# A change to a kernel

A Trainium2 kernel in raw Bass. Each change is traced through the code before it is run; then its result is given, and at the end why.

## The inputs

From the reference program:

~~~python
D_MODEL = 1024
BATCH = 1
SEQ = 128
DEPTH = 2
DEC_BATCH = 1
DEC_SEQ = 256
PAST_LEN = 128
GRID_W = 64
N_MIXERS = 2
N_MLSTM_LAYERS = (DEPTH + 1) // 2
N_ATTN_LAYERS = DEPTH // 2
EPS = 1e-6
M_HEADS = 4
M_DQK = D_MODEL // (2 * M_HEADS)
M_DV = D_MODEL // M_HEADS
M_CHUNK = 128
M_CONV_W = 3
M_QK_DIM = 2 * M_HEADS * M_DQK
M_V_DIM = M_HEADS * M_DV
M_IN_DIM = M_QK_DIM + M_V_DIM + M_V_DIM + 4 * M_HEADS
M_F_BIAS_LO = 3.0
M_F_BIAS_HI = 6.0
A_HEADS = 16
A_KV_HEADS = 4
A_HEAD_DIM = D_MODEL // A_HEADS
A_ROPE_AXIS = A_HEAD_DIM // 2
ROPE_THETA = 10000.0
Q_BLOCK = 128
A_QKV_DIM = (A_HEADS + 2 * A_KV_HEADS) * A_HEAD_DIM
P_HEADS = 8
P_NKEYS = 128
P_NEXPERTS = P_NKEYS * P_NKEYS
P_DKEY = 256
P_TOPK = 16
P_TOKEN_BLOCK = 128
kernel_name = 'hybrid_mlstm_gqa_peer_diffusion_step'
~~~

The reference program's inputs, by name, type and shape:

~~~text
x_prompt: float32 [1, 128, 1024]
x_sample: float32 [1, 256, 1024]
state_mlstm_C: float32 [1, 1, 2, 4, 128, 256]
state_mlstm_n: float32 [1, 1, 2, 4, 128]
state_mlstm_m: float32 [1, 1, 2, 4]
cache_attn_k: float32 [1, 1, 4, 128, 64]
cache_attn_v: float32 [1, 1, 4, 128, 64]
c: float32 [1, 1024]
c_ctx: float32 [1024]
ada_w: float32 [2, 1024, 6144]
ada_b: float32 [2, 6144]
norm_g: float32 [2, 2, 1024]
final_g: float32 [1024]
mlstm_w_in: float32 [1, 1024, 3088]
mlstm_conv_w: float32 [1, 3, 1024]
mlstm_conv_b: float32 [1, 1024]
mlstm_gate_b: float32 [1, 16]
mlstm_head_g: float32 [1, 1024]
mlstm_w_out: float32 [1, 1024, 1024]
attn_w_qkv: float32 [1, 1024, 1536]
attn_q_g: float32 [1, 64]
attn_k_g: float32 [1, 64]
attn_w_out: float32 [1, 1024, 1024]
peer_w_q: float32 [2, 1024, 2048]
peer_subkeys: float32 [2, 8, 2, 128, 128]
peer_u: float32 [2, 16384, 1024]
peer_v: float32 [2, 16384, 1024]
~~~

## The kernel

This version passes the check below. Parts that the changes do not touch are left out, as marked.

~~~python
import concourse.bass as bass
from concourse import mybir
from contextlib import ExitStack
import numpy as np
F32 = mybir.dt.float32
U32 = mybir.dt.uint32
ALU = mybir.AluOpType
ACT = mybir.ActivationFunctionType
AX = mybir.AxisListType
P = 128
D = 1024
KC = D // P
EPS = 1e-6
DEPTH = 2
MH, DQK, DV = 4, 128, 256
KSCALE = DQK ** -0.5
AH, AKV, HD = 16, 4, 64
ASCALE = HD ** -0.5
QKV = (AH + 2 * AKV) * HD
PH, NKEYS, TOPK = 8, 128, 16
NSETS = 2 * PH
EXPERTS = NKEYS * NKEYS
SLOTS = PH * TOPK
GS = 2
GROUPS = SLOTS // GS
QUARTERS = 4
QH = PH // QUARTERS
RING = 6
WC = 256
WRING = 3
BANKS = 6
NEG = -1.0e30
SIDE_PLACES = [(0, 1, 3, 4, 5), (1, 3, 5), (1, 3, 5), (0, 1, 3, 4, 5), (1, 3, 5), (1, 3, 5)]
BLOCKS = {"P": [0], "S": [1, 2]}
COND = [0, 1, 1]
# ... lines 36 to 42 left out
NSMALL = _at
def plan():
    def norm(l, w, g):
        for b in BLOCKS[g]:
            yield ("NORM", l, w, b)
            yield ("NT", l, w, b)
    def mlstm(g):
# ... lines 50 to 56 left out
        for d in range(2):
            order = list(range(nb))[::1 - 2 * d]
            for n, b in enumerate(order):
                yield ("MLA", g, d, b)
                yield ("MLB", g, d, b)
                if g == "P" or n < nb - 1:
                    yield ("MLC", g, d, b)
        yield ("MLN", g)
# ... lines 65 to 67 left out
    def attention(g):
        nb = len(BLOCKS[g])
        yield from norm(1, 0, g)
        yield from (("AQKV", g, h) for h in range(3))
        if g == "S":
            yield ("AC", g)
        yield from (("AN", g, b) for b in range(nb))
        yield from (("AT", g, b) for b in range(nb))
        yield from (("AS", g, b, kv) for b in range(nb) for kv in range(AKV))
        yield ("T2", 1, g)
        yield from (("OUT", 1, g, h) for h in range(2))
    def choice(l, g, b, quarters, queries):
        for q in quarters:
            if queries:
                yield ("PQ", l, g, q)
            yield from ((k, l, g, b, q) for k in ("PS", "PT", "PC", "PG"))
    def cost(s):
        both = "S" in s
        return {"MLQK": 13, "MLV": 13, "MLO": 13, "OUT": 13, "PQ": 13, "AQKV": 13, "AS": 11, "MOD": 10}.get(s[0], 0) / (2 - both) \
            or {"MLA": 8, "MLG": 8, "MLN": 10, "PS": 4, "PC": 5, "PG": 7, "PT": 5, "AN": 12, "CONV": 6, "NT": 4}.get(s[0], 6)
    def spread(l, b, steps):
        steps = list(steps)
        total = sum(cost(s) for s in steps)
        done = spent = 0
        chosen = QUARTERS - sum(s[0] == "PG" and (s[1], BLOCKS[s[2]][s[3]]) == (l, b) for s in steps)
        for s in steps:
            upto = min(int((GROUPS - 4) * spent / total), chosen * GROUPS // QUARTERS)
            if upto > done:
                yield ("GROUPS", l, b, done, upto)
                done = upto
            yield s
            spent += cost(s)
            chosen += s[0] == "PG" and (s[1], BLOCKS[s[2]][s[3]]) == (l, b)
        yield ("GATE", l, b)
        yield ("GROUPS", l, b, done, GROUPS)
        yield ("FIN", l, b)
    yield ("INIT",)
    yield from (("MOD", 0, q) for q in range(2))
    context = list(mlstm("P"))
    for s in context:
        if s == ("MLB", "P", 0, 0):
            yield ("MOD", 0, 2)
        if s == ("MLC", "P", 0, 0):
            yield ("MOD", 0, 3)
        if s == ("MLB", "P", 1, 0):
            yield ("MOD", 0, 4)
        if s == ("MLC", "P", 1, 0):
            yield ("MOD", 0, 5)
        yield s
    yield from norm(0, 1, "P")
    for q in range(QUARTERS):
        yield ("PQ", 0, "P", q)
        yield ("PS", 0, "P", 0, q)
        if q == 0:
            yield from ((k, 0, "P", 0, 0) for k in ("PT", "PC", "PG"))
    rest = [(k, 0, "P", 0, q) for q in range(1, QUARTERS) for k in ("PT", "PC", "PG")]
    first, others, every = range(1), range(1, QUARTERS), range(QUARTERS)
    yield from spread(0, 0, [*rest, *mlstm("S"), *norm(0, 1, "S"), *choice(0, "S", 0, first, True)])
    yield from spread(0, 1, [*choice(0, "S", 0, others, True), *choice(0, "S", 1, every, False),
                             *(("MOD", 1, q) for q in range(6))])
    yield from spread(0, 2, [*attention("P"), *norm(1, 1, "P"), *choice(1, "P", 0, every, True)])
    yield from spread(1, 0, [*attention("S"), *norm(1, 1, "S"), *choice(1, "S", 0, first, True)])
    yield from spread(1, 1, [*choice(1, "S", 0, others, True), *choice(1, "S", 1, every, False), ("FG",), ("YOUT", 0)])
    yield from spread(1, 2, [("YOUT", 1)])
    yield ("YOUT", 2)
PLAN = list(plan())
def in_order(who):
    late = {"P": (), "A": ("NT", "MLQK", "MLV", "MLO", "AQKV", "PQ", "OUT", "T2", "PS"),
            "D": ("NT", "MLQK", "MLV", "MLO", "AQKV", "PQ", "OUT", "T2", "PS", "MOD")}[who]
    order, i = [], 0
    while i < len(PLAN):
        if PLAN[i][0] in late and PLAN[i + 1][0] == "GROUPS":
            order += [i + 1, i]
            i += 2
        else:
            order.append(i)
            i += 1
    return order
def psum_tiles(s):
    k = s[0]
    nb = len(BLOCKS[s[1]]) if len(s) > 1 and s[1] in ("P", "S") else 0
    if k == "MOD":
        return "AADADADD"
    if k == "NT":
        return "AD"
    if k == "MLQK":
        return "AAAA"
    if k in ("MLV", "MLO", "AQKV"):
        return "A" * (2 * nb)
    if k == "MLG":
        return "DD"
    if k == "MLA":
        return "DDA"
    if k == "MLB":
        return "AD" * MH if s[1] == "S" else "D" * MH
    if k == "MLC":
        return "D" * (1 + MH)
    if k == "T2":
        return "A" * (2 * len(BLOCKS[s[2]]) + 2)
    if k == "OUT":
        return "D" * (2 * len(BLOCKS[s[2]]))
    if k == "PQ":
        return "AAAA"
    if k == "PS":
        return "D" if s[4] else "DAA"
    if k == "AC":
        return "A"
    if k == "AT":
        return "AAA"
    if k == "AS":
        return "AAAADDDDD"
    if k in ("GATE", "FG"):
        return "AA"
    return ""
MOD_ROWS, MOD_COLUMNS = (0, 1, 3, 5), (2, 4, 6, 7)
def weight_tiles(s, A):
    k = s[0]
    def cols(w, first, n, per):
        w = w.rearrange("(k p) n -> p k n", p=P)
        return [(w[:, :, (first + j) * WC:(first + j + 1) * WC], per * (j + 1) - 1) for j in range(n)]
    if k == "MOD":
        w = A["ada_w"][s[1]].rearrange("(p k) n -> p k n", p=P)
        return [(w[:, :, (4 * s[2] + j) * WC:(4 * s[2] + j + 1) * WC], MOD_ROWS[j]) for j in range(4)]
    if k == "MLQK":
        return cols(A["mlstm_w_in"][0], 2 * s[2], 2, 2)
    if k == "MLV":
        return cols(A["mlstm_w_in"][0], 4 + 2 * s[2], 2, len(BLOCKS[s[1]]))
    if k == "MLO":
        return cols(A["mlstm_w_in"][0], 8 + 2 * s[2], 2, len(BLOCKS[s[1]]))
    if k == "AQKV":
        return cols(A["attn_w_qkv"][0], 2 * s[2], 2, len(BLOCKS[s[1]]))
    if k == "OUT":
        w = A["mlstm_w_out"] if s[1] == 0 else A["attn_w_out"]
        return cols(w[0], 2 * s[3], 2, len(BLOCKS[s[2]]))
    if k == "PQ":
        return cols(A["peer_w_q"][s[1]], 2 * s[3], 2, 2)
    if k == "PS":
        n = 2 * QH * NKEYS
        return [(A["subkeys"][s[1], :, s[4] * n:(s[4] + 1) * n], 0)]
    return []
def weight_loads(A):
    loads, turns, free_at, tiles = [], {}, {}, 0
    early = True
    for s in PLAN:
        for src, last in weight_tiles(s, A):
            n = len(loads)
            place = n % (WRING + RING * GS) if early else n % WRING
            turns[place] = turns.get(place, 0) + 1
            loads.append((src, place, turns[place], free_at.get(place, 0)))
            free_at[place] = tiles + last + 1
        tiles += len(psum_tiles(s))
        early = early and s[0] != "PS"
    return loads
ACT_ENDS = ("INIT", "CONV")
IDLE = {"P": ("INIT", "NORM", "CONV", "MLN", "PT", "PC", "PG", "AN", "FIN", "YOUT"), "A": ("PT", "PC", "OUT", "FIN"),
        "D": ("INIT", "MLQK", "PQ", "AQKV", "T2", "AC", "GATE", "FG")}
def dve_ends(s):
    return s[0] in ("MLV", "MLG", "MLB", "MLN", "MLO", "OUT", "PT", "PC", "PG", "AN", "FIN", "YOUT", "NORM") \
        or (s[0] == "MOD" and s[2] in (1, 4))
def needed(i, who):
    s = PLAN[i]
    def after(*kinds):
        return max(j for j in range(i) if PLAN[j][0] in kinds) + 1
    if s[0] in ("MLQK", "MLV", "MLG", "PQ", "AQKV"):
        return after("NT")
    if s[0] == "MOD":
        return after("INIT")
    if s[0] == "MLO" and who == "P":
        return after("NT")
    if s[0] == "OUT" and who == "P":
        return after("T2")
    if s[0] == "PS" and who != "D":
        return after("PQ")
    if s[0] == "AS" and who == "P":
        return after("AT")
    return i
def has_side(order, ring):
    return ring in SIDE_PLACES[order]
def side_sums(n):
    return sum(has_side(g // GROUPS, g % RING) for g in range(n))
def trunk(nc, A, O):
    ctx = ExitStack()
    with ctx:
        def sb(name, shape, dt=F32):
            return ctx.enter_context(nc.sbuf_tensor(name, shape, dt))
        def sem(name):
            return ctx.enter_context(nc.semaphore(name))
        rows = sb("rows", [P, RING * GS, 2 * D])
        wt = sb("wt", [P, WRING, KC * WC])
        x = sb("x", [P, 3, D])
        xb = sb("xb", [P, 2, D])
        hT = sb("hT", [P, KC, 2 * P])
        small = sb("small", [P, NSMALL])
        diag = sb("diag", [P, RING * GS, P])
        eidx = sb("eidx", [P, 3, SLOTS], U32)
        gate = sb("gate", [P, 3, SLOTS])
        act_in = sb("act_in", [P, RING, GS])
        act_out = sb("act_out", [P, RING, GS])
        wv = sb("wv", [P, RING, GS])
        cs = sb("cs", [P, KC, 32])
        side = sb("side", [P, D])
        modT = sb("modT", [P, DEPTH, 48, 2])
        gain = sb("gain", [P, DEPTH, 2, KC, 2])
        mod_rows = sb("mod_rows", [P, 2, WC])
        st = sb("st", [P, 256])
        ARENA = 8220
        arena = sb("arena", [P, ARENA])
        def cst(name):
            a, n = SMALL[name]
            return small[:, a:a + n]
# ... lines 278 to 284 left out
        def area(at, *shape):
            n = 1
            for v in shape:
                n *= v
            assert at + n <= ARENA, (at, shape)
            a = arena[:, at:at + n]
            if len(shape) == 2:
                a = a.rearrange("p (a b) -> p a b", b=shape[1])
            if len(shape) == 3:
                a = a.rearrange("p (a b c) -> p a b c", b=shape[1], c=shape[2])
            return a, at + n
# ... lines 296 to 302 left out
        W = xn[:, 0:512].rearrange("p (h n) -> p h n", n=P)
        WT = xn[:, 512:1024].rearrange("p (h n) -> p h n", n=P)
        Nn = sb("Nn", [P, MH, DV + 1])
        Nflat = Nn[:].rearrange("p a b -> p (a b)")
        gbc = Nflat[:, 0:D]
        final_gain = hT[:].rearrange("p a b -> p (a b)")[:, 0:D]
        qkv, at = area(D, 2, QKV)
        qTa, at = area(at, AH // 2, 2 * P)
        kTa, at = area(at, AKV, 3 * P)
        kdup, at = area(at, AKV, 2, HD)
        vc = xn[:, 3 * 2 * P:D].rearrange("p (v n) -> p v n", n=HD)
        sq20 = area(D + 2 * QKV, 20 * HD)[0]
        prA = [hT[:].rearrange("p a b -> p (a b)")[:, i * 3 * P:(i + 1) * 3 * P] for i in range(4)]
        pTa = [xn[:, i * 3 * P:(i + 1) * 3 * P] for i in range(2)]
        qTp, at = area(D, NSETS, 2 * P)
        sc, at = area(at, NSETS, NKEYS)
        cand, at = area(at, PH // 2, TOPK * TOPK)
        top1 = Nflat[:, 0:256].rearrange("p (s k) -> p s k", k=TOPK)
        i1f = Nflat[:, 256:512].rearrange("p (s k) -> p s k", k=TOPK)
        topc = Nflat[:, 512:640].rearrange("p (s k) -> p s k", k=TOPK)
        pij = Nflat[:, 640:896].rearrange("p (a s) -> p a s", a=2)
        i1u = xn[:, 0:256].bitcast(U32).rearrange("p (s k) -> p s k", k=TOPK)
        posu = xn[:, 256:384].bitcast(U32).rearrange("p (s k) -> p s k", k=TOPK)
        piju = xn[:, 384:640].bitcast(U32).rearrange("p (a s) -> p a s", a=2)
        e12 = xn[:, 640:896].rearrange("p (a s) -> p a s", a=2)
        def cols(a, n):
            return st[:, a:a + n]
        ssq, ms, sd, rstd = (cols(i * 20, 20) for i in range(4))
        ig = cols(80, 16).rearrange("p (b d h) -> p b d h", b=2, d=2)
        nlf = cols(96, 16).rearrange("p (b d h) -> p b d h", b=2, d=2)
        bt = cols(112, 32).rearrange("p (b n) -> p b n", b=2)
        rcol = cols(144, 16).rearrange("p (b d h) -> p b d h", b=2, d=2)
        mst = cols(160, 8).rearrange("p (d h) -> p d h", d=2)
        rall, rmx, nMp = cols(168, 4), cols(172, 4), cols(176, 4)
        t12, ae = cols(180, 8), cols(188, 8)
        dww, dw = cols(196, 8), cols(204, 8)
        den, rden = cols(212, 4), cols(216, 4)
        mpp = cols(220, 4)
        smx, nsmx, rsum, rrs = cols(224, 4), cols(228, 4), cols(232, 4), cols(236, 4)
        gsum, grec = cols(240, 8), cols(248, 8)
        gtmp = xn[:, 0:128].rearrange("p (a n) -> p a n", a=4)
        gates_all = gtmp[:, 0].rearrange("p (b n) -> p b n", b=2)
        acc = ctx.enter_context(nc.psum_tensor("acc", [P, D], F32))
        banks = [ctx.enter_context(nc.psum_tensor(f"bank{i}", [P, 512], F32)) for i in range(BANKS)]
        inputs_in = sem("inputs_in")
        w_in = [sem(f"weights_in{i}") for i in range(WRING + RING * GS)]
        loads = weight_loads(A)
        rows_in = [sem(f"rows_in{i}") for i in range(RING * GS)]
        tile_full = sem("tile_full")
        act_freed, dve_freed = sem("act_emptied_tile"), sem("dve_emptied_tile")
        freed = {"A": act_freed, "D": dve_freed}
        act_step, dve_step = sem("act_step"), sem("dve_step")
        act_chain, dve_chain = sem("act_chain"), sem("dve_chain")
        zeroed = sem("zeroed")
        squares, mean_sq, root = sem("squares"), sem("mean_sq"), sem("root")
        convolved, abs_gate, soft_gate, log_gate = sem("convolved"), sem("abs_gate"), sem("soft_gate"), sem("log_gate")
        decay_rows, maxima, probs_raw = sem("decay_rows"), sem("maxima"), sem("probs_raw")
        carry_in, carry_exp, state_in, state_out = sem("carry_in"), sem("carry_exp"), sem("state_in"), sem("state_out")
        key_pairs, cache_in, row_max, kv_done = sem("key_pairs"), sem("cache_in"), sem("row_max"), sem("kv_done")
        tops, top_exp, experts_chosen = sem("tops"), sem("top_exp"), sem("experts_chosen")
        dots, gelus, weighted, diags, summed = sem("dots"), sem("gelus"), sem("weighted"), sem("diags"), sem("summed")
        side_summed, side_zero = sem("side_summed"), sem("side_zero")
        sum_read, y_done, stored = sem("sum_read"), sem("y_done"), sem("stored")
        def places(who):
            owner, seen = [], {}
            place = {"first": 0, "chain": 0}
            before = []
            total = {"A": 0, "D": 0, "acts": 0, "dves": 0}
            for s in PLAN:
                before.append((len(owner), total["A"], total["D"], total["acts"], total["dves"]))
                for e in psum_tiles(s):
                    total[e] += 1
                    owner.append((e, total[e]))
                total["acts"] += s[0] in ACT_ENDS
                total["dves"] += dve_ends(s)
            def begin(i):
                place["first"] = before[i][0]
                return (0, 0, 0, 0, 0) if PLAN[i][0] in (*IDLE[who], "GROUPS") else before[needed(i, who)]
            def tile(j):
                return banks[(place["first"] + j) % BANKS]
            def full(j):
                return place["first"] + j + 1
            def by(j):
                return freed[owner[place["first"] + j][0]]
            def emptied(j):
                return owner[place["first"] + j][1]
            def next_of(sem, k=1):
                key = id(sem)
                seen[key] = seen.get(key, 0) + k
                return seen[key]
            def one():
                place["chain"] += 1
                return 1
            def noted():
                return place["chain"]
            return begin, tile, full, by, emptied, next_of, one, noted
        def weight_place(i):
            a = wt[:, i, :] if i < WRING else rows[:, i - WRING, :]
            return a.rearrange("p (k n) -> p k n", k=KC)
        def tok(b):
            return slice(b * P, (b + 1) * P)
        GORDER = [(0, 0), (0, 1), (0, 2), (1, 0), (1, 1), (1, 2)]
        def run_groups(eng, s, body, last_ones):
            _, l, b, lo, hi = s
            order = GORDER.index((l, b))
            base = order * GROUPS
            def straight(g0, g1):
                for g in range(g0, g1):
                    n = base + g
                    body(order, n, g * GS, n % RING, n // RING, g)
            g = lo
            if g < 3:
                straight(g, min(3, hi))
                g = min(3, hi)
            whole = (hi - g) // RING
            if whole >= 2:
                with eng.Fori(0, whole) as i:
                    for k in range(RING):
                        n = base + g + k
                        body(order, i * RING + n, i * (RING * GS) + (g + k) * GS, n % RING, i + n // RING, None)
                g += whole * RING
            straight(g, hi)
            if hi == GROUPS:
                last_ones(order, base + GROUPS)
        block = ctx.enter_context(nc.Block())
        @block.sync
        def _(sp):
            sp.dma_start(small[:], A["small"]).then_inc(inputs_in, 16)
            sp.dma_start(x[:, 0, :], A["x_prompt"][0]).then_inc(inputs_in, 16)
            sp.dma_start(x[:, 1:3, :], A["x_sample"][0].rearrange("(b p) n -> p b n", p=P)).then_inc(inputs_in, 16)
            for src, place, turn, free in loads:
                if free:
                    sp.wait_ge(tile_full, free)
                to = weight_place(place)
                if len(src.shape) == 2:
                    to = to.rearrange("p k n -> p (k n)")[:, 0:src.shape[1]]
                sp.dma_start(to, src).then_inc(w_in[place], 16)
        @block.gpsimd
        def _(pool):
            for n, (l, b) in enumerate(GORDER):
                for g in range(n * GROUPS, (n + 1) * GROUPS):
                    if g % (GROUPS // QUARTERS) == 0:
                        pool.wait_ge(experts_chosen, g // (GROUPS // QUARTERS) + 1)
                    if g >= RING:
                        pool.wait_ge(summed, g - RING + 1)
                        if side_sums(g - RING + 1):
                            pool.wait_ge(side_summed, side_sums(g - RING + 1))
                    for j in range(GS):
                        r = (g % RING) * GS + j
                        slot = (g - n * GROUPS) * GS + j
                        nc.gpsimd.indirect_dma_start(
                            out=rows[:, r, :], out_offset=None, in_=A["uv"],
                            in_offset=bass.IndirectOffsetOnAxis(ap=eidx[:, b, slot:slot + 1], axis=0))\
                            .then_inc(rows_in[r], 16)
        @block.tensor
        def _(pe):
            begin, tile, full, by, emptied, next_of, one, noted = places("P")
            used = [0]
            def open_tile(j):
                if full(j) > BANKS:
                    pe.wait_ge(by(j - BANKS), emptied(j - BANKS))
                return tile(j)
            def mm(out, lhsT, rhs, start, stop):
                return nc.tensor.matmul(out, lhsT, rhs, start=start, stop=stop)
            def weights():
                _, place, turn, _ = loads[used[0]]
                used[0] += 1
                pe.wait_ge(w_in[place], 16 * turn)
                return weight_place(place)
            def product(out, lhs, rhs):
                for k in range(KC):
                    last = mm(out, lhs(k), rhs(k), k == 0, k == KC - 1)
                return last
            def transposes(out, ins):
                for i, a in enumerate(ins):
                    last = nc.tensor.transpose(out[:, i * P:(i + 1) * P], a, ident)
                return last
            def by_token(n_tiles, blocks):
                for j in range(n_tiles):
                    w = weights()
                    for b in range(blocks):
                        t = open_tile(j * blocks + b)
                        product(t[:, 0:WC], lambda k: hT[:, k, tok(b)], lambda k: w[:, k, :]).then_inc(tile_full, 1)
            def by_feature(n_tokens):
                for j in range(2):
                    w = weights()
                    for i in range(2):
                        t = open_tile(2 * j + i)
                        product(t[:, 0:n_tokens], lambda k: w[:, k, i * P:(i + 1) * P],
                                lambda k: hT[:, k, 0:n_tokens]).then_inc(tile_full, 1)
            def on_all_partitions(j, column):
                for i in range(2):
                    t = open_tile(j + i)
                    for k in range(4):
                        last = mm(t[:, k * P:(k + 1) * P], column(4 * i + k).to_broadcast([P, P]), ident, True, True)
                    last.then_inc(tile_full, 1)
            def add_up(order, n, ring, first):
                pe.wait_ge(diags, n + 1)
                for j in range(GS - has_side(order, ring)):
                    r = ring * GS + j
                    for h in range(2):
                        last = nc.tensor.matmul(acc[:, h * 512:(h + 1) * 512], diag[:, r, :],
                                                rows[:, r, D + h * 512:D + (h + 1) * 512],
                                                start=first and j == 0, stop=True, skip_group_check=True)
                last.then_inc(summed, 1)
            def group(order, n, slot, ring, turn, g):
                if g == 2 and n >= GROUPS:
                    pe.wait_ge(sum_read, n // GROUPS)
                if g is None or g >= 2:
                    add_up(order, n - 2, (ring - 2) % RING, g == 2)
            def last_groups(order, n):
                add_up(order, n - 2, (n - 2) % RING, False)
                add_up(order, n - 1, (n - 1) % RING, False)
            pe.wait_ge(inputs_in, 48)
            for n_entry in in_order("P"):
                s = PLAN[n_entry]
                k = s[0]
                tiles, by_act, by_dve, acts, dves = begin(n_entry)
# ... lines 521 to 526 left out
                if dves:
                    pe.wait_ge(dve_step, dves)
                if k == "GROUPS":
                    run_groups(pe, s, group, last_groups)
                    continue
                if k == "MOD":
                    for j in range(5):
# ... lines 534 to 540 left out
                        if j:
                            t = open_tile(MOD_COLUMNS[j - 1])
                            pe.wait_ge(by(MOD_ROWS[j - 1]), emptied(MOD_ROWS[j - 1]))
                            for i in range(2):
                                last = mm(t[:, 2 * i:2 * i + 2], mod_rows[:, (j - 1) % 2, i * P:(i + 1) * P], cst("pick"), True, True)
                            last.then_inc(tile_full, 1)
                elif k == "NT":
# ... lines 548 to 556 left out
                elif k == "MLG":
# ... lines 558 to 564 left out
                    for b in range(nb):
                        for d in range(2):
                            mm(t[:, b * 16 + d * 4:b * 16 + d * 4 + 4], tri[:, d, :], nlf[:, b, d, :], True, True)
                        last = mm(t[:, b * 16 + 8:b * 16 + 16], ones, nlf[:, b].rearrange("p d h -> p (d h)"), True, True)
                    last.then_inc(tile_full, 1)
                elif k == "MLA":
                    _, g, d, b = s
                    pe.wait_ge(decay_rows, next_of(decay_rows))
                    t = open_tile(0)
                    mm(t[:], ones, W.rearrange("p h n -> p (h n)"), True, True).then_inc(tile_full, 1)
                    t = open_tile(1)
                    for h in range(MH):
                        last = mm(t[:, h * P:(h + 1) * P], cv[:, h, tok(b)], cv[:, 4 + h, tok(b)], True, True)
                    last.then_inc(tile_full, 1)
                    pe.wait_ge(by(1), emptied(1))
                    transposes(open_tile(2), [W[:, h, :] for h in range(MH)]).then_inc(tile_full, 1)
                elif k == "MLB":
                    _, g, d, b = s
                    per = 2 if g == "S" else 1
                    if g == "S" and b == d:
                        pe.wait_ge(state_in, next_of(state_in, 32))
                    for h in range(MH):
                        if g == "S":
                            t = open_tile(per * h)
                            mm(t[:, 0:DV + 1], cv[:, h, tok(b)], Cst[:, h, :], True, True).then_inc(tile_full, 1)
                        t = open_tile(per * h + per - 1)
                        mm(t[:, 0:DV + 1], WT[:, h, :], va[:, b, h, :], True, True).then_inc(tile_full, 1)
                elif k == "MLC":
                    _, g, d, b = s
                    transposes(open_tile(0), [cv[:, 4 + h, tok(b)] for h in range(MH)]).then_inc(tile_full, 1)
                    pe.wait_ge(by(0), emptied(0))
                    for h in range(MH):
                        t = open_tile(1 + h)
                        mm(t[:, 0:DV + 1], W[:, h, :], va[:, b, h, :], True, True).then_inc(tile_full, 1)
                elif k == "T2":
                    _, l, g = s
                    src = hm if l == 0 else qkv
                    for b in range(len(BLOCKS[g])):
                        for i in range(2):
# ... lines 604 to 608 left out
                elif k == "PQ":
                    by_feature(P * len(BLOCKS[s[2]]))
                elif k == "PS":
                    _, l, g, b, part = s
                    w = weights().rearrange("p k n -> p (k n)")
                    t = open_tile(0)
                    for q in range(2 * QH):
                        last = mm(t[:, q * P:(q + 1) * P], qTp[:, 2 * QH * part + q, tok(b)], w[:, q * NKEYS:(q + 1) * NKEYS], True, True)
                    last.then_inc(tile_full, 1)
                    if part == 0:
# ... lines 619 to 632 left out
                elif k == "AS":
                    _, g, b, kv = s
                    nk = 1 if g == "P" else 3
                    for i in range(4):
                        h = kv * 4 + i
                        half = slice((h % 2) * HD, (h % 2 + 1) * HD)
                        t = open_tile(i)
                        mm(t[:, 0:nk * P], qTa[half, h // 2, tok(b)], kTa[half, kv, 0:nk * P], True, True)\
                            .then_inc(tile_full, 1)
                    def values(i):
                        pe.wait_ge(by(4 + i), emptied(4 + i))
                        for c in range(nk):
                            v = vc[:, kv, :] if nk == 3 and c == 0 else \
                                qkv[:, c - (nk == 3), (AH + AKV + kv) * HD:(AH + AKV + kv + 1) * HD]
                            last = mm(out[:, i * HD:(i + 1) * HD], pTa[i % 2][:, c * P:(c + 1) * P], v,
                                      c == 0, c == nk - 1)
                        return last
# ... lines 650 to 663 left out
        def _(act):
            begin, tile, full, by, emptied, next_of, one, noted = places("A")
            sent = {"stored": 0, "state_out": 0}
            def f(out, in_, func, **kw):
                return nc.scalar.activation(out, in_, func, **kw)
            def copy_tile(j, out, n=512, view=None):
                act.wait_ge(tile_full, full(j))
                t = tile(j)[:, 0:n]
                f(out, view(t) if view else t, ACT.Copy).then_inc(act_freed, 1)
            def rsqrt_parts(src, n=D):
                f(xn, src, ACT.Square, accum_out=ssq[:, 0:1]).then_inc(squares, 1)
                act.wait_ge(mean_sq, next_of(mean_sq))
                f(sd[:, 0:1], ms[:, 0:1], ACT.Sqrt).then_inc(root, 1)
            def diagonals(order, n, ring):
                act.wait_ge(weighted, n + 1)
                for j in range(GS - has_side(order, ring)):
                    last = f(diag[:, ring * GS + j, :], ident, ACT.Copy, scale=wv[:, ring, j:j + 1])
                last.then_inc(diags, 1)
            def group(order, n, slot, ring, turn, g):
                act.wait_ge(dots, n + 1)
                f(act_out[:, ring, :], act_in[:, ring, :], ACT.Gelu).then_inc(gelus, 1)
                if g != 0:
                    diagonals(order, n - 1, (ring - 1) % RING)
            def last_groups(order, n):
                diagonals(order, n - 1, (n - 1) % RING)
            def store(out, in_):
                act.dma_start(out, in_).then_inc(stored, 16)
                sent["stored"] += 1
            act.wait_ge(inputs_in, 48)
            for n_entry in in_order("A"):
                s = PLAN[n_entry]
                k = s[0]
                tiles, by_act, by_dve, acts, dves = begin(n_entry)
# ... lines 697 to 704 left out
                if dves:
                    act.wait_ge(dve_step, dves)
                if k == "GROUPS":
                    run_groups(act, s, group, last_groups)
                    continue
# ... lines 710 to 721 left out
                elif k == "NT":
# ... lines 723 to 725 left out
                    t = tile(0)
                    place = tok(b - (b > 0))
                    for q in range(4):
                        last = f(hT[:, q, place], t[:, q * P:(q + 1) * P], ACT.Identity,
                                 scale=gain[:, l, w, q, c:c + 1], bias=modT[:, l, 24 * w + q, c:c + 1])
                    last.then_inc(act_freed, 1)
# ... lines 732 to 756 left out
                elif k == "MLA":
                    _, g, d, b = s
                    if g == "S" and b == d:
                        act.dma_start(Cst[:, :, 0:DV], A["state_mlstm_C"][0, 0, d].rearrange("h p v -> p h v"))\
                            .then_inc(state_in, 16)
                        act.dma_start(Cst[:, :, DV], A["state_mlstm_n"][0, 0, d].rearrange("h p -> p h"), allow_slow_non_contiguous=True)\
                            .then_inc(state_in, 16)
                    act.wait_ge(maxima, next_of(maxima))
# ... lines 765 to 776 left out
                elif k == "MLC":
# ... lines 778 to 780 left out
                    if g == "P":
                        act.wait_ge(by(MH), emptied(MH))
                        act.dma_start(O["new_C"][0, 0, d].rearrange("h p v -> p h v"), Cst[:, :, 0:DV]).then_inc(state_out, 16)
                        act.dma_start(O["new_n"][0, 0, d].rearrange("h p -> p h"), Cst[:, :, DV], allow_slow_non_contiguous=True).then_inc(state_out, 16)
                        act.dma_start(O["new_m"][0, 0, d:d + 1, :], mst[0:1, d, :]).then_inc(state_out, 16)
                        sent["state_out"] += 3
# ... lines 787 to 796 left out
                elif k == "T2":
                    _, l, g = s
                    nb = len(BLOCKS[g])
                    for b in range(nb):
                        for i in range(2):
                            act.wait_ge(tile_full, full(2 * b + i))
                            t = tile(2 * b + i)
                            if l == 0:
                                for q in range(4):
                                    last = f(hT[:, 4 * i + q, tok(b)], t[:, q * P:(q + 1) * P], ACT.Copy,
                                             scale=cst("head_g")[:, 4 * i + q:4 * i + q + 1])
                            else:
                                last = f(hT[:, 4 * i:4 * i + 4, tok(b)], t[:].rearrange("p (q n) -> p q n", n=P), ACT.Copy)
                            last.then_inc(act_freed, 1)
                    for i in range(2):
                        copy_tile(2 * nb + i, gbc[:, i * 512:(i + 1) * 512])
                elif k == "PQ":
                    _, l, g, q = s
                    n = P * len(BLOCKS[g])
                    for i in range(4):
                        copy_tile(i, qTp[:, 4 * q + i, 0:n], n)
                elif k == "PS":
                    _, l, g, b, part = s
                    for i in range(2 * (part == 0)):
                        copy_tile(1 + i, xb[:, GORDER.index((l, BLOCKS[g][b])) % 2, i * 512:(i + 1) * 512])
                elif k == "PG":
                    tc = topc[:, s[4] * QH:(s[4] + 1) * QH, :]
                    act.wait_ge(tops, next_of(tops))
# ... lines 825 to 852 left out
                elif k == "AS":
                    _, g, b, kv = s
                    n = P if g == "P" else 3 * P
                    for i in range(4):
                        act.wait_ge(row_max, next_of(row_max))
# ... lines 858 to 867 left out
                elif k == "YOUT":
                    b = s[1]
                    rsqrt_parts(x[:, b, :])
                    act.wait_ge(y_done, next_of(y_done))
                    store(O["y_prompt"][0] if b == 0 else O["y_sample"][0, tok(b - 1), :], x[:, b, :])
            act.wait_ge(stored, 16 * sent["stored"])
            act.wait_ge(state_out, 16 * sent["state_out"])
        @block.vector
        def _(dve):
            begin, tile, full, by, emptied, next_of, one, noted = places("D")
            V = nc.vector
            def bc(ap, n):
                return ap.unsqueeze(len(ap.shape)).to_broadcast([*ap.shape, n])
            def rsqrt(n, width):
                V.tensor_scalar(ms[:, 0:n], ssq[:, 0:n], 1.0 / width, EPS, ALU.mult, ALU.add).then_inc(mean_sq, 1)
                dve.wait_ge(root, next_of(root))
                V.reciprocal(rstd[:, 0:n], sd[:, 0:n]).then_inc(dve_chain, one())
                dve.wait_ge(dve_chain, noted())
# ... lines 886 to 904 left out
            def weigh(b, n, slot, ring):
                dve.wait_ge(gelus, n + 1)
                g = gate[:, b, slot:slot + GS] if isinstance(slot, int) else gate[:, b, bass.ds(slot, GS)]
                V.tensor_tensor(wv[:, ring, :], act_out[:, ring, :], g, ALU.mult).then_inc(weighted, 1)
            def add_up(n, ring):
                dve.wait_ge(weighted, n + 1)
                V.scalar_tensor_tensor(side[:], rows[:, ring * GS + GS - 1, D:2 * D], wv[:, ring, GS - 1:GS], side[:],
                                       ALU.mult, ALU.add).then_inc(side_summed, 1)
            def group(b, place):
                def body(order, n, slot, ring, turn, g):
                    if g == 0:
                        V.memset(side[:], 0.0).then_inc(side_zero, 1)
                        dve.wait_ge(side_zero, n // GROUPS + 1)
                    for j in range(GS):
                        r = ring * GS + j
                        dve.wait_ge(rows_in[r], turn * 16 + 16)
                        last = V.tensor_tensor_reduce(out=rows[:, r, 0:D], in0=rows[:, r, 0:D], in1=xb[:, place, :],
                                                      scale=1.0, scalar=0.0, op0=ALU.mult, op1=ALU.add,
                                                      accum_out=act_in[:, ring, j:j + 1])
                    last.then_inc(dots, 1)
                    if g != 0:
                        weigh(b, n - 1, slot - GS, (ring - 1) % RING)
                        if has_side(order, (ring - 1) % RING):
                            add_up(n - 1, (ring - 1) % RING)
                return body
            def last_groups(b):
                def body(order, n):
                    weigh(b, n - 1, SLOTS - GS, (n - 1) % RING)
                    if has_side(order, (n - 1) % RING):
                        add_up(n - 1, (n - 1) % RING)
                return body
            V.memset(cs[:], 0.0).then_inc(zeroed, 1)
            dve.wait_ge(inputs_in, 48)
            for n_entry in in_order("D"):
                s = PLAN[n_entry]
                k = s[0]
                tiles, by_act, by_dve, acts, dves = begin(n_entry)
# ... lines 942 to 949 left out
                if dves:
                    dve.wait_ge(dve_step, dves)
                if k == "GROUPS":
                    if s[3] == 0:
                        dve.wait_ge(experts_chosen, QUARTERS * GORDER.index((s[1], s[2])) + 1)
                    run_groups(dve, s, group(s[2], GORDER.index((s[1], s[2])) % 2), last_groups(s[2]))
                    continue
                if noted():
# ... lines 958 to 976 left out
                elif k == "NT":
# ... lines 978 to 980 left out
                    t = tile(1)
                    place = tok(b - (b > 0))
                    for q in range(4):
                        last = V.tensor_scalar(hT[:, 4 + q, place], t[:, q * P:(q + 1) * P], gain[:, l, w, 4 + q, c:c + 1],
                                               modT[:, l, 24 * w + 4 + q, c:c + 1], ALU.mult, ALU.add)
                    last.then_inc(dve_freed, 1)
# ... lines 987 to 1006 left out
                elif k == "MLG":
# ... lines 1008 to 1026 left out
                    if g == "P":
                        V.memset(mst, 0.0).then_inc(dve_chain, one())
                    else:
                        V.tensor_copy(mst.rearrange("p d h -> p (d h)"), cst("m0")).then_inc(dve_chain, one())
                    dve.wait_ge(tile_full, full(1))
# ... lines 1032 to 1061 left out
                elif k == "MLB":
                    _, g, d, b = s
                    for h in range(MH):
                        if g == "S":
# ... lines 1066 to 1069 left out
                            dve.wait_ge(by(2 * h + 1), emptied(2 * h + 1))
                        else:
                            dve.wait_ge(tile_full, full(h))
                            t = tile(h)
# ... lines 1074 to 1084 left out
                    if d == 0:
                        V.tensor_tensor(out, Nn[:, :, 0:DV], bc(rden, DV), ALU.mult).then_inc(dve_step, 1)
                    else:
                        V.tensor_tensor(Nn[:, :, 0:DV], Nn[:, :, 0:DV], bc(rden, DV), ALU.mult).then_inc(dve_chain, one())
                        dve.wait_ge(dve_chain, noted())
                        V.tensor_tensor(out, out, Nn[:, :, 0:DV], ALU.add).then_inc(dve_step, 1)
                elif k == "MLC":
# ... lines 1092 to 1104 left out
                    V.tensor_tensor(W, t[:].rearrange("p (h n) -> p h n", n=P), bc(dw[:, 4:8], P), ALU.mult).then_inc(dve_freed, 1)
                    if g == "P" and d == 1:
                        dve.wait_ge(state_out, 48)
                    for h in range(MH):
                        dve.wait_ge(tile_full, full(1 + h))
                        t = tile(1 + h)
                        if g == "P":
                            last = V.tensor_copy(Cst[:, h, :], t[:, 0:DV + 1])
                        else:
                            last = V.scalar_tensor_tensor(Cst[:, h, :], Cst[:, h, :], dw[:, h:h + 1], t[:, 0:DV + 1],
                                                          ALU.mult, ALU.add)
# ... lines 1116 to 1286 left out
                elif k == "FIN":
                    _, l, b = s
                    dve.wait_ge(summed, (GORDER.index((l, b)) + 1) * GROUPS)
                    dve.wait_ge(side_summed, side_sums((GORDER.index((l, b)) + 1) * GROUPS))
                    V.tensor_tensor(xn, acc[:], side[:], ALU.add).then_inc(sum_read, 1)
                    dve.wait_ge(sum_read, next_of(sum_read))
# ... lines 1293 to 1302 left out
_OUTS = [("y_prompt", (1, 128, 1024)), ("y_sample", (1, 256, 1024)), ("new_C", (1, 1, 2, 4, 128, 256)),
# ... lines 1304 to 1307 left out
    def by_feature(a):
        return np.ascontiguousarray(a).reshape(-1, P).T
    def everywhere(a):
        return np.broadcast_to(np.ascontiguousarray(a).reshape(1, -1), (P, a.size))
# ... lines 1312 to 1331 left out
def kernel(**inputs):
# ... lines 1333 to 1342 left out
    A = {n: nc.dram_tensor(f"in_{n}", a.shape, mybir.dt.from_np(a.dtype), kind="ExternalInput").ap() for n, a in arrays.items()}
    O = {n: nc.dram_tensor(f"out_{n}", shape, F32, kind="ExternalOutput").ap() for n, shape in _OUTS}
# ... lines 1345 to 1348 left out
~~~

## The check

Each version is built for the chip and then run in the instruction-level simulator with its race detector on. The run must end, and the outputs must be finite and agree with the reference within bounds. A version can fail by a data race, a semaphore race, a deadlock, NaN or inf, wrong values, a read of memory that it has not written, or a refusal by the build. The simulator fills memory that was never written with NaN and refuses most reads of bytes that still belong to an earlier tile. The race detector takes semaphore waits and drains, with what follows from them, as order. Queue order serves between TensorE's matmuls and transposes, except in the row-tile case below; on another engine it does not order a compute instruction's write after an earlier compute instruction's read, whatever the distance. It also counts as data races, when nothing orders them, two engines on one PSUM bank and 32-partition quadrant, reads included; two matmuls from different row tiles of one tiling mode into one bank and quadrant; and two Pool instructions in which different Q7 cores both read or both write the same 16 partitions, the cores being counted from each operand's start partition. A wait on an engine's compute instruction covers its earlier compute instructions. Most reads of SBUF or PSUM bytes last written under another tensor's name are refused, padding included.

## Change 1, to the kernel above

~~~diff
--- before.py
+++ after.py
@@ -118,7 +118,7 @@
     for q in range(QUARTERS):
         yield ("PQ", 0, "P", q)
         yield ("PS", 0, "P", 0, q)
-        if q == 0:
+        if q == 2:
             yield from ((k, 0, "P", 0, 0) for k in ("PT", "PC", "PG"))
     rest = [(k, 0, "P", 0, q) for q in range(1, QUARTERS) for k in ("PT", "PC", "PG")]
     first, others, every = range(1), range(1, QUARTERS), range(QUARTERS)
@@ -131,6 +131,7 @@
     yield from spread(1, 2, [("YOUT", 1)])
     yield ("YOUT", 2)
 PLAN = list(plan())
+FIRST_SCORES = ("PS", 0, "P", 0, 0)
 def in_order(who):
     late = {"P": (), "A": ("NT", "MLQK", "MLV", "MLO", "AQKV", "PQ", "OUT", "T2", "PS"),
             "D": ("NT", "MLQK", "MLV", "MLO", "AQKV", "PQ", "OUT", "T2", "PS", "MOD")}[who]
@@ -142,6 +143,11 @@
         else:
             order.append(i)
             i += 1
+    if who == "D":
+        for k in ("PG", "PC", "PT"):
+            i = PLAN.index((k, 0, "P", 0, 0))
+            order.remove(i)
+            order.insert(order.index(PLAN.index(FIRST_SCORES)) + 1, i)
     return order
 def psum_tiles(s):
     k = s[0]
@@ -207,17 +213,16 @@
     return []
 def weight_loads(A):
     loads, turns, free_at, tiles = [], {}, {}, 0
-    early = True
-    for s in PLAN:
+    last_early = PLAN.index(("PS", 0, "P", 0, QUARTERS - 1))
+    for i, s in enumerate(PLAN):
         for src, last in weight_tiles(s, A):
             n = len(loads)
-            place = n % (WRING + RING * GS) if early else n % WRING
+            place = n % (WRING + RING * GS) if i <= last_early else n % WRING
             turns[place] = turns.get(place, 0) + 1
             loads.append((src, place, turns[place], free_at.get(place, 0)))
             free_at[place] = tiles + last + 1
         tiles += len(psum_tiles(s))
-        early = early and s[0] != "PS"
-    return loads
+    return loads, free_at
 ACT_ENDS = ("INIT", "CONV")
 IDLE = {"P": ("INIT", "NORM", "CONV", "MLN", "PT", "PC", "PG", "AN", "FIN", "YOUT"), "A": ("PT", "PC", "OUT", "FIN"),
         "D": ("INIT", "MLQK", "PQ", "AQKV", "T2", "AC", "GATE", "FG")}
@@ -228,6 +233,8 @@
     s = PLAN[i]
     def after(*kinds):
         return max(j for j in range(i) if PLAN[j][0] in kinds) + 1
+    if s in [(k, *FIRST_SCORES[1:]) for k in ("PT", "PC", "PG")]:
+        return PLAN.index(FIRST_SCORES) + 1
     if s[0] in ("MLQK", "MLV", "MLG", "PQ", "AQKV"):
         return after("NT")
     if s[0] == "MOD":
@@ -346,7 +353,7 @@
         banks = [ctx.enter_context(nc.psum_tensor(f"bank{i}", [P, 512], F32)) for i in range(BANKS)]
         inputs_in = sem("inputs_in")
         w_in = [sem(f"weights_in{i}") for i in range(WRING + RING * GS)]
-        loads = weight_loads(A)
+        loads, last_use = weight_loads(A)
         rows_in = [sem(f"rows_in{i}") for i in range(RING * GS)]
         tile_full = sem("tile_full")
         act_freed, dve_freed = sem("act_emptied_tile"), sem("dve_emptied_tile")
@@ -450,6 +457,8 @@
                     for j in range(GS):
                         r = (g % RING) * GS + j
                         slot = (g - n * GROUPS) * GS + j
+                        if g < RING:
+                            pool.wait_ge(tile_full, last_use[WRING + r])
                         nc.gpsimd.indirect_dma_start(
                             out=rows[:, r, :], out_offset=None, in_=A["uv"],
                             in_offset=bass.IndirectOffsetOnAxis(ap=eidx[:, b, slot:slot + 1], axis=0))\
~~~

### Trace

1. The hunks, in order.
 - `plan()`: the trio PT, PC, PG of quarter 0, prompt block, moves from after PS 0 to after PS 2. PLAN order and running counts in `before` change in this stretch.
 - `FIRST_SCORES` names the entry PS 0 of layer 0, prompt.
 - `in_order("D")`: VectorE's trio is placed directly behind PS 0.
 - `weight_loads`: weights use the 15 places (3 of `wt`, 12 of `rows`) through PS 3 instead of PS 0, and `free_at` is returned too.
 - `needed()`: the trio's base becomes the index after PS 0.
 - `trunk` unpacks `loads, last_use`.
 - Pool: for `g < RING`, a wait on `tile_full` before each gather.

2. The new stretch of PLAN reads PQ0, PS0, PQ1, PS1, PQ2, PS2, PT0, PC0, PG0, PQ3, PS3. `spread` starts behind it. `rest` still holds quarters 1 to 3, so each quarter appears once. In `spread(0, 0, ...)`, `chosen` starts at 4 minus the number of PG steps for block 0 in the list: 3 are there, so it is 1. Quarter 0 is chosen before the first GROUPS, as the formula requires.

3. VectorE's order. The loop inserts PG, then PC, then PT, each at one past PS 0. The outcome is PS0, PT0, PC0, PG0, PQ1 (idle), PS1, PQ2 (idle), PS2, PQ3 (idle), PS3. No GROUPS lies in this stretch, so the swaps above do not touch it. `order.index(PLAN.index(FIRST_SCORES))` finds a unique value.
 ScalarE and TensorE keep PLAN order. ScalarE runs PQ0, PS0, PQ1, PS1, PQ2, PS2, PG0, PQ3, PS3, because PT and PC are idle for it.

4. Early weights. PS 0 to PS 3 and PQ 1 to PQ 3 now use `n % 15`. Reuse within a place waits through `free`, with `free_at = tiles + last + 1`. For PS, `last` is 0: its first tile. For PQ, `per` is 2, so its two loads end at tiles 2 and 4. Each matches the last tile that reads the weight. A PS source of 2*QH*NKEYS = 512 columns fits the 2048 of a place.
 After PS 3, loads use only places 0 to 2, whose `free_at` entries carry over, and their `turns` continue, so `w_in` counts stay right.

5. Can a gather overwrite a weight in `rows`? Pool waits for `experts_chosen >= 1`, which can now come before PQ1 to PQ3 are multiplied. The added wait `pool.wait_ge(tile_full, last_use[WRING + r])` covers the matmuls that read place 3 + r. Six groups of two touch r = 0 to 11, which is every row place. There are at least 8 MOD loads before, plus MLQK, MLV, MLO and OUT, so each key exists. No weight goes to `rows` after PS 3. The load itself is ordered before the matmul by `w_in`. This hunk closes.

6. Banks. Call PS0's tiles t0 (D), t1, t2 (A); PQ1's are t3 to t6 (A); PS1's is t7 (D); PQ2's are t8 to t11 (A); PS2's is t12 (D); PQ3's start at t13. With BANKS = 6, `open_tile` for t8 to t11 needs t2 to t5, and t12 needs t6, all ScalarE's. t13 is the first that needs t7. Thus on bank reuse alone, PQ2 can be multiplied and copied while VectorE is still in the trio. The bank ring does not close a cycle before ScalarE's PG0.

7. The step-start waits. `begin(i)` returns `before[needed(i, who)]`: tiles, A-freed, D-freed, acts, dves. The trio's own base is now the index after PS0, so ScalarE's PG0 asks only for what PS0 and earlier entries gave. For PQ1 and PQ2, `after("NT")` reaches back before all of this. Both close.

8. PS on TensorE and ScalarE: `if s[0] == "PS" and who != "D": return after("PQ")`. For PS1 this is the index after PQ1, where the D total includes t0. VectorE frees t0 in PS0, before the trio. That is fine.
 For PS2 it is the index after PQ2. The entries before that index include PS1, and `psum_tiles` gives `"D" if s[4]` for it, so the D total now includes t7. Let F be the count of D tiles through t0; PS1's base asks for `dve_freed >= F`, and PS2's asks for `dve_freed >= F + 1`.

9. Who raises `dve_freed` to F + 1? Only VectorE's handling of PS1, since t7 is owned by D. By step 3, VectorE reaches PS1 only behind PG0. PT0, PC0 and PG0 own no tile, so they add nothing to `dve_freed`.

10. Does VectorE's PG0 need ScalarE? ScalarE's PG branch starts with `act.wait_ge(tops, next_of(tops))`, and the semaphores `tops` and `top_exp` form an exchange for the gate softmax: VectorE gives the chosen scores, ScalarE gives the exponentials back, and VectorE forms `gsum` and `grec`. The VectorE side and the `top_exp` increment are left out, but an exponential used for the gate must be waited for inside VectorE's PG.
 ScalarE reaches its PG0 only after its PS2. Its PS2 body is empty, `range(2 * (part == 0))`, but PS is not in `IDLE["A"]`, so `begin` and the step-start waits still run.

11. Are D-freed counts really waited for there? The lines between `tiles, by_act, by_dve, acts, dves = begin(n_entry)` and `if dves:` are left out: six on TensorE, eight on ScalarE. The unpacked names have no other printed use, and the sizes match one two-line `if` per remaining count: three on TensorE, which fills the tiles itself, and four on ScalarE. The wait on `dve_freed` is therefore read off the names and not from the printed line.

12. The cycle that follows:
 - VectorE in PG0 waits for `top_exp`, due from ScalarE's PG0.
 - ScalarE stands at the start of PS2 waiting for `dve_freed >= F + 1`.
 - That increment is VectorE's PS1, queued behind its PG0.
 Each engine runs its queue in order, so neither step can go round the other. TensorE also stops at PS2 on the same count, and Pool waits for `experts_chosen`, which PG0 has not given.
 In the version before, PG0 came ahead of PQ1 on all engines, so the cycle was absent. The changed `needed()` relaxes only the trio's base, not PS2's.

13. Remaining places. `dve_step` increments for PT0, PC0 and PG0 now come earlier in time than in PLAN, and a wait by PLAN order for entries ahead of them asks for a smaller total, already given by earlier steps. As to data hazards between the early trio and PQ1 to PS3, `sc`, `top1` and `topc` are split by quarter. No SBUF size changes.

14. Weighing. The Pool guard and load places close. The certain-looking fault is PS2's base count, which includes a VectorE tile that VectorE frees only after a handshake with ScalarE placed behind that wait. It depends on no timing, and stops the run before any output is stored. The left-out wait lines and the left-out VectorE side of PG are the remaining doubt. The forecast is a deadlock.

Verdict before the run: it deadlocks (chance of passing: 12 in 100).

### Result

The version deadlocked.

~~~text
DeadlockException: Deadlock detected!
simulate(): machine quiescent with 8 timeline(s) still parked — deadlock:
  Core 0: ACT waits for DVE, DVE waits for ACT.
  The program has branches, so an instruction said to be still to come may never run.
  Core 0: ACT is stuck at I-8929 (EventSemaphore, just after kernel.py:677): dve_emptied_tile (Sem130) is 55 and must be >= 56. DVE I-12569 (TensorCopy, kernel.py:1173) would add 1, but comes 7 instructions after I-12556, where DVE is stuck; 172 more instructions would add to it.
  Core 0: DVE is stuck at I-12556 (TensorReduce, kernel.py:1223): top_exp (Sem155) is 0 and must be >= 1. ACT I-8935 (Activation, kernel.py:677) would add 1, but comes 7 instructions after I-8929, where ACT is stuck; 23 more instructions would add to it.
  Core 0: SP is stuck at I-151 (DMACopy, kernel.py:446): tile_full (Sem128) is 118 and must be >= 130. PE I-4348 (Matmult, kernel.py:475) would add 1, but comes 5 instructions after I-4343, where PE is stuck; 417 more instructions would add to it.
  Core 0: PE is stuck at I-4343 (EventSemaphore, just before kernel.py:475): dve_emptied_tile (Sem130) is 55 and must be >= 56. DVE I-12569 (TensorCopy, kernel.py:1173) would add 1, but comes 7 instructions after I-12556, where DVE is stuck; 172 more instructions would add to it.
  Core 0: PL is stuck at I-357 (RegisterMove, just before kernel.py:462): tile_full (Sem128) is 118 and must be >= 119. PE I-4348 (Matmult, kernel.py:475) would add 1, but comes 5 instructions
~~~

## Trying a fix

Steps 8 to 12 found this: ACT at PS2 needs `dve_emptied_tile` 56, has 55, while DVE waits in PG0 for `top_exp` 1, has 0. The PL line is cut. ScalarE's empty PS2 needs no such count; TensorE's wait can stay, so `needed()` is mended for ScalarE alone.

~~~diff
--- before.py
+++ after.py
@@ -235,4 +235,6 @@
         return max(j for j in range(i) if PLAN[j][0] in kinds) + 1
     if s in [(k, *FIRST_SCORES[1:]) for k in ("PT", "PC", "PG")]:
+        return PLAN.index(FIRST_SCORES) + 1
+    if s == (*FIRST_SCORES[:4], 2) and who == "A":
         return PLAN.index(FIRST_SCORES) + 1
     if s[0] in ("MLQK", "MLV", "MLG", "PQ", "AQKV"):
~~~

ScalarE's PS2 now asks only for counts through PS0, so it can reach PG0 and raise `top_exp`. VectorE then frees PS1's tile, which releases TensorE and, through `tile_full`, SP and Pool. PS3 keeps its full base, and PS2 copies nothing on ScalarE. The risk is a hazard in left-out choice lines, or a race in the early gathers that the deadlock hid; the disjoint quarters make a pass likely. Chance of passing: 80 in 100.

The patched version passed the check.

The run confirms that relaxing ScalarE's PS 2 alone breaks the cycle; the patched version was not run on a chip. The patch cures the fault and gives up no part of the change. TensorE still waits at PS 2 until VectorE empties PS 1's tile behind its PG 0, as it did in the change itself. The printed code shows no other place to mend. The forecast's disjoint quarters rested partly on left-out lines.

## Why change 1 failed

The rule comes from the code and the message: a wait must not need an increment queued behind its own dependents. A prefix count over PLAN is safe only while the engine that gives the increments places ahead of them no step that needs what the waiting engine does behind that wait. Before the change, PG 0 preceded PQ 1 in every order. The Trainium skill's page on debugging hangs lists unsatisfiable semaphore waits as a cause, so a chip would hang too.

The trace in hindsight. The forecast was right. Steps 8 to 12 decided it. Step 12 is false in "Pool waits for `experts_chosen`": the message has Pool at `tile_full` 118, needing 119, the wait that the change added; 119 is PS 2's tile. Step 14 is false in "before any output is stored": ScalarE issues the stores of `new_C`, `new_n` and `new_m` in the prompt block's MLC steps, ahead of PS 0, and VectorE had already passed `dve.wait_ge(state_out, 48)` there. Step 10 (the `top_exp` wait inside VectorE's PG) and step 11 (the `dve_freed` wait at step start) rested on left-out lines; the message confirms both, and TensorE's stop as well. Step 13's split of `sc` by quarter was also a guess; the patched version keeps that order and passed the check.

To carry over. When one engine's step order is moved away from a shared plan, recompute every prefix-count wait of the other engines between the old and new place, even at steps whose body is empty. Check that no awaited increment now stands behind a handshake whose other half the waiting engine reaches only after that wait.
